# A change to a kernel

A Trainium2 kernel in Tile for eight cores. Each change is traced through the code before it is run; then its result is given, and at the end why.

## The inputs

From the reference program:

~~~python
D_MODEL = 2048
BATCH = 1
SEQ = 256
DEPTH = 1
N_META = 16
MIX_WIDTH = D_MODEL
POOL_WIDTH = MIX_WIDTH // 2
CONV_WIDTH = MIX_WIDTH - POOL_WIDTH
POOL_WINDOWS = (2, 4, 8, 16)
N_POOL_GROUPS = len(POOL_WINDOWS)
POOL_GROUP_DIM = POOL_WIDTH // N_POOL_GROUPS
CONV_HEADS = 8
CONV_KSIZE = 31
IN_WIDTH = POOL_WIDTH + 2 * CONV_WIDTH
PEER_HEADS = 8
PEER_NKEYS = 128
PEER_EXPERTS = PEER_NKEYS * PEER_NKEYS
PEER_QDIM = 256
PEER_HALF = PEER_QDIM // 2
PEER_TOPK = 16
PEER_ROWS = 16
RMS_EPS = 1e-6
LN_EPS = 1e-5
kernel_name = "hymba_pool_conformer_peer_block"
_drawn_inputs = setup_float32
def setup_float32(seed: int = 0) -> dict:
    key = jax.random.key(0)
    ks = jax.random.split(key, 20)
    f32 = jnp.float32
    D, L = D_MODEL, DEPTH
    def nrm(k, shape, scale):
        return jax.random.normal(k, shape, f32) * scale
    return {
        "x": nrm(ks[0], (BATCH, SEQ, D), 1.0),
        "meta_tokens": nrm(ks[1], (N_META, D), 1.0),
        "mix_norm_g": 1.0 + nrm(ks[2], (L, D), 0.02),
        "w_in": nrm(ks[3], (L, D, IN_WIDTH), D ** -0.5),
        "pool_w": nrm(ks[4], (L, N_POOL_GROUPS, POOL_GROUP_DIM, POOL_GROUP_DIM), POOL_GROUP_DIM ** -0.5),
        "pool_scale": 1.0 + nrm(ks[5], (L, POOL_WIDTH), 0.02),
        "conv_dw_w": nrm(ks[6], (L, CONV_KSIZE, CONV_WIDTH), CONV_KSIZE ** -0.5),
        "conv_dw_b": nrm(ks[7], (L, CONV_WIDTH), 0.02),
        "conv_ln_g": 1.0 + nrm(ks[8], (L, CONV_WIDTH), 0.02),
        "conv_ln_b": nrm(ks[9], (L, CONV_WIDTH), 0.02),
        "conv_pw_w": nrm(ks[10], (L, CONV_WIDTH, CONV_WIDTH), CONV_WIDTH ** -0.5),
        "conv_pw_b": nrm(ks[11], (L, CONV_WIDTH), 0.02),
        "w_out": nrm(ks[12], (L, MIX_WIDTH, D), MIX_WIDTH ** -0.5),
        "ffn_norm_g": 1.0 + nrm(ks[13], (L, D), 0.02),
        "peer_wq": nrm(ks[14], (L, D, PEER_HEADS * PEER_QDIM), D ** -0.5),
        "peer_keys": nrm(ks[15], (L, PEER_HEADS, 2, PEER_NKEYS, PEER_HALF), PEER_HALF ** -0.5),
        "peer_down": nrm(ks[16], (L, PEER_EXPERTS, D), D ** -0.5),
        "peer_up": nrm(ks[17], (L, PEER_EXPERTS, D), 0.5),
        "final_norm_g": 1.0 + nrm(ks[18], (D,), 0.02),
    }
def setup_float32(seed=0):
    import zlib
    import numpy as np
    out = dict(_drawn_inputs(seed))
    spreads = {}
    factors = {}
    for name, (base, spread) in spreads.items():
        noise = np.random.default_rng([zlib.crc32(name.encode()), seed]).standard_normal(out[name].shape)
        drawn = base * np.exp(spread * noise) if base else spread * noise
        out[name] = __import__('jax').numpy.asarray(drawn.astype(out[name].dtype))
    for name, factor in factors.items():
        out[name] = (out[name] * factor).astype(out[name].dtype)
    return out
def setup_inputs():
    return {k: jnp.asarray(v).astype(jnp.bfloat16) for k, v in setup_float32(0).items()}
~~~

## The kernel

This version passes the check below.

~~~python
from contextlib import ExitStack
from concourse import mybir
import concourse.bass as bass
BF = mybir.dt.bfloat16
F32 = mybir.dt.float32
U32 = mybir.dt.uint32
ALU = mybir.AluOpType
AF = mybir.ActivationFunctionType
AX = mybir.AxisListType
X8 = ("core_a", "core_b", "hbm")
RG = [list(range(8))]
P = 128
D = 2048
T = 256
NM = 16
TT = T + NM
RMS_EPS = 1e-6
LN_EPS = 1e-5
NEG = -3.0e38
DEPTH = 3
RING = 6
WQ_AT = (8, 9, 10, 11)
def input_shard_spec():
    return {
        "conv_dw_w": (None, None, X8),
        "conv_dw_b": (None, X8),
        "pool_scale": (None, X8),
        "conv_pw_w": (None, None, X8),
        "conv_pw_b": (None, X8),
        "w_out": (None, None, X8),
        "ffn_norm_g": (None, X8),
        "final_norm_g": (X8,),
        "peer_wq": (None, None, X8),
        "peer_keys": (None, X8, None, None, None),
        "peer_down": (None, X8, None),
        "peer_up": (None, X8, None),
    }
def kernel(tc, ins, outs):
    nc = tc.nc
    out = outs[0]
    pid = nc.partition_id()
    grp = pid // 2
    half = pid % 2
    SYNC = mybir.DependencyInfo(mybir.DependencyClass.Sync, mybir.DependencyReason.DATA)
    chain = []
    class Ordered:
        def __init__(self, eng):
            self.eng = eng
        def __getattr__(self, op):
            f = getattr(self.eng, op)
            def call(*args, **kw):
                return tc.keep_in_program_order(f(*args, **kw))
            return call
    pe, dve, act_, pool, sp = (Ordered(e) for e in (nc.tensor, nc.vector, nc.scalar, nc.gpsimd, nc.sync))
    act_.preload_act_table(AF.Silu)
    def load(dst, src, paced=True):
        i = sp.dma_start(out=dst, in_=src)
        if paced:
            if len(chain) >= DEPTH:
                tc.add_manual_dep(i.ins, chain[-DEPTH].ins.name, SYNC, reason="pace loads")
            chain.append(i)
        return i
    with tc.sbuf_pool(name="persist", bufs=1) as pp:
        def T1(shape, dt, name):
            return pp.tile(shape, dt, name=name)
        f1 = [T1([P, 8, 130], F32, f"f1_{a}") for a in range(2)]
        b1 = [T1([P, 8, 256], BF, f"b1_{a}") for a in range(2)]
        f3 = [T1([P, 8, 129], F32, f"f3_{a}") for a in range(2)]
        bk = [T1([P, 3, P], BF, f"bk_{a}") for a in range(2)]
        p1 = [T1([P, 130], F32, f"p1_{a}") for a in range(2)]
        p3 = p1
        p2 = [T1([P, 256], BF, f"p2_{a}") for a in range(2)]
        pk = [T1([48, P], BF, f"pk_{a}") for a in range(2)]
        V16 = lambda t: t[:].bitcast(BF)
        dT = T1([P, 8, 2048], F32, "dT")
        dTv = dT[:].rearrange("p k e -> p (k e)").bitcast(BF).rearrange("p (k e two) -> p k e two", k=8, two=2)
        gel = [T1([P, 2048], BF, f"gel{a}") for a in range(2)]
        act = [T1([P, 16, P], BF, f"act{a}") for a in range(2)]
        wq = T1([P, 16, 256], BF, "wq")
        keysT = T1([P, 2, P], F32, "keysT")
        h2t = T1([P, 2, 256], F32, "h2t")
        gfin = T1([P, 256], F32, "gfin")
        rs3 = T1([P, 2], F32, "rs3")
        ident = T1([P, P], BF, "ident")
        identf = T1([P, P], F32, "identf")
        onesf = T1([P, P], F32, "onesf")
        onesb = T1([P, 1], BF, "onesb")
        iota = T1([P, P], BF, "iota")
        mhalf = T1([P, 4], F32, "mhalf")
        pool.memset(mhalf[:], -0.5)
        def rsqrt(ap, n):
            pool.tensor_tensor(ap, ap, mhalf[:, 0:n], ALU.pow)
        with tc.collective(replica_groups=RG, sems=16,
                           shared_outs=[t[:] for t in f1 + b1 + f3 + bk]) as cc, ExitStack() as ctx:
            sems = list(cc.sems)
            sent = {}
            def gather(dst, src, k):
                sent[k] = dst, cc.remote_dma_broadcast_einops(dst, src, remote_sem=sems[k], repeat="R p f -> S p R f")
            def scatter(dst, src, k):
                sent[k] = dst, cc.remote_dma_broadcast_einops(dst, src, remote_sem=sems[k],
                                                              rearrange="R p S f -> S p R f")
            def arrive(k):
                dst, n = sent[k]
                cc.wait_inc(sems[k], n, acquire=[dst])
            ptp = ctx.enter_context(tc.psum_pool(name="ptp", bufs=2))
            with tc.psum_pool(name="pfl", bufs=2) as pfl, tc.psum_pool(name="pmm", bufs=4) as pmm:
                ring = []
                wqsrc = ins["peer_wq"][0].rearrange("(r p two) c -> p r (two c)", p=P, two=2)
                dnt = pp.tile([P, RING, 512], F32, name="dnt")
                evac = [0]
                late_loads = []
                def next_piece():
                    n = len(ring)
                    if n == 32:
                        return
                    if n in WQ_AT:
                        q = WQ_AT.index(n)
                        load(wq[:, 4 * q:4 * q + 4].rearrange("p (r two) c -> p r (two c)", two=2),
                             wqsrc[:, 2 * q:2 * q + 2])
                    i, b = n // 2, n % 2
                    load(dnt[:, n % RING, :].bitcast(BF), ins["peer_down"][0, i * P:(i + 1) * P, b * 1024:(b + 1) * 1024])
                    ring.append(n)
                def fill(cnt, engines="DA"):
                    for _ in range(cnt):
                        n = evac[0]
                        if n == 32:
                            return
                        evac[0] += 1
                        i, b = n // 2, n % 2
                        t = pfl.tile([P, 512], F32, name="tf")
                        for k in range(4):
                            pe.transpose(t[:, k * P:(k + 1) * P], dnt[:, n % RING, k * P:(k + 1) * P], identf[:])
                        src = t[:].rearrange("p (k e) -> p k e", k=4)
                        dst = dT[:, b * 4:(b + 1) * 4, i * P:(i + 1) * P]
                        if engines[n % len(engines)] == "A":
                            act_.copy(dst, src)
                        else:
                            dve.tensor_copy(dst, src)
                        next_piece()
                        if late_loads:
                            late_loads[0](2 if len(ring) < 32 else 4)
                def MM():
                    return pmm.tile([P, 512], F32, name="mm")
                def TP():
                    return ptp.tile([P, 1024], BF, name="tp")
                with tc.sbuf_pool(name="early", bufs=1) as ep:
                    def E1(shape, dt, name):
                        return ep.tile(shape, dt, name=name)
                    xt = [E1([P, D], BF, f"xt{a}") for a in range(2)]
                    mt = wq[0:NM, 0:8, :].rearrange("p a b -> p (a b)")
                    mt2 = E1([P, 256], BF, "mt2")
                    win = E1([P, 3, 16, P], BF, "win")
                    vr1 = E1([48, P], BF, "vr1")
                    vr2 = E1([22, P], BF, "vr2")
                    vcol = E1([P, 72], F32, "vcol")
                    wsrc = ins["w_in"][0].rearrange("(k p) c -> p k c", p=P)
                    rows = lambda ap, n: ap.rearrange("(a b) -> a b", a=n) if len(ap.shape) == 1 else ap
                    act_.dma_start(out=vr1[0:16, :], in_=rows(ins["mix_norm_g"][0], 16))
                    load(xt[0][:], ins["x"][0, 0:P, :], False)
                    act_.dma_start(out=vr1[16:47, :], in_=ins["conv_dw_w"][0])
                    act_.dma_start(out=vr1[47:48, :], in_=rows(ins["conv_dw_b"][0], 1))
                    load(mt2[:], ins["meta_tokens"][:, :].flatten().rearrange("(p f) -> p f", p=P), False)
                    load(mt, ins["meta_tokens"][:, :], False)
                    load(win[:, 1], wsrc[:, :, bass.ds(pid * P + 1024, P)], False)
                    load(win[:, 2], wsrc[:, :, bass.ds(pid * P + 2048, P)], False)
                    load(win[:, 0], wsrc[:, :, bass.ds(pid * P, P)], False)
                    load(xt[1][:], ins["x"][0, P:T, :], False)
                    def small_loads():
                        for r0, n, ap in ((0, 8, ins["conv_ln_g"][0]), (8, 8, ins["conv_ln_b"][0]),
                                          (16, 1, ins["pool_scale"][0]), (17, 1, ins["conv_pw_b"][0]),
                                          (18, 2, ins["ffn_norm_g"][0].rearrange("(p two) -> two p", two=2)), (20, 2, ins["final_norm_g"][:])):
                            pool.dma_start(out=vr2[r0:r0 + n, :], in_=rows(ap, n))
                    pwl = E1([P, 2, P], BF, "pwl")
                    pww = E1([P, 8, P], BF, "pww")
                    xo = E1([P, 2, 256], BF, "xo")
                    wo = E1([P, 16, 256], BF, "wo")
                    keyt = E1([P, 2, P], BF, "keyt")
                    load(pww[:], ins["conv_pw_w"][0].rearrange("(k p) c -> p k c", p=P))
                    load(pwl[:], ins["pool_w"][0, bass.ds(grp, 1), :, bass.ds(half * P, P)]
                         .rearrange("o (j p) c -> p (o j) c", p=P))
                    load(xo[:], ins["x"][0].rearrange("(a p) d -> p a d", p=P)[:, :, bass.ds(pid * 256, 256)])
                    load(keyt[:], ins["peer_keys"][0, 0].rearrange("q n d -> n q d"))
                    wosrc = ins["w_out"][0].rearrange("(k p) c -> p k c", p=P)
                    for q in range(4):
                        load(wo[:, 4 * q:4 * q + 4], wosrc[:, 4 * q:4 * q + 4])
                    pool.memset(onesf[:], 1.0)
                    pool.affine_select(out=identf[:], in_=onesf[:], compare_op=ALU.is_equal, fill=0.0, base=0,
                                            pattern=[[-1, P]], channel_multiplier=1)
                    pool.tensor_copy(ident[:], identf[:])
                    pool.memset(onesb[:], 1.0)
                    pool.iota(iota[:], pattern=[[1, P]], base=0, channel_multiplier=0,
                                   allow_small_or_imprecise_dtypes=True)
                    sel8 = E1([P, NM], F32, "sel8")
                    pool.memset(sel8[:], 1.0)
                    pool.affine_select(out=sel8[:], in_=sel8[:], compare_op=ALU.is_ge, fill=0.0, base=0,
                                            pattern=[[-8, NM]], channel_multiplier=1)
                    pool.affine_select(out=sel8[:], in_=sel8[:], compare_op=ALU.is_ge, fill=0.0, base=7,
                                            pattern=[[8, NM]], channel_multiplier=-1)
                    inv = E1([P, 4], F32, "inv")
                    for w in range(4):
                        pool.memset(inv[:, w:w + 1], 1.0 / (2 << w))
                    isel = E1([P, 1], F32, "isel")
                    pool.tensor_copy(isel[:], inv[:, bass.ds(grp, 1)])
                    small_loads()
                    tps = TP()
                    pe.transpose(tps[:, 0:48], vr1[:], ident[0:48, 0:48])
                    dve.tensor_copy(vcol[:, 0:48], tps[:, 0:48])
                    V = lambda c: vcol[:, c:c + 1]
                    ssq = E1([P, 3], F32, "ssq")
                    rc = E1([P, 3], F32, "rc")
                    dg = E1([P, TT], F32, "dg")
                    rstd = E1([P, TT], F32, "rstd")
                    xT = E1([P, 16, TT], BF, "xT")
                    dve.memset(rc[:, 2:3], 1.0)
                    pool.memset(dg[:, 0:NM], 0.0)
                    def stats(a):
                        if a == 0:
                            act_.activation(gel[1][:, 0:256], mt2[:], AF.Square, accum_out=ssq[:, 2:3])
                            act_.activation(gel[0][:, 0:D], xt[0][:], AF.Square, accum_out=ssq[:, 0:1])
                            pm_ = MM()
                            pe.matmul(pm_[0:NM, 0:1], sel8[:], ssq[:, 2:3], start=True, stop=True)
                            dve.tensor_scalar(rc[0:NM, 2:3], pm_[0:NM, 0:1], 1.0 / D, RMS_EPS, ALU.mult, ALU.add)
                            dve.tensor_scalar(rc[:, 0:1], ssq[:, 0:1], 1.0 / D, RMS_EPS, ALU.mult, ALU.add)
                            pool.tensor_tensor(rc[:, 0:3:2], rc[:, 0:3:2], mhalf[:, 0:2], ALU.pow)
                        else:
                            act_.activation(gel[0][:, 0:D], xt[1][:], AF.Square, accum_out=ssq[:, 1:2])
                            dve.tensor_scalar(rc[:, 1:2], ssq[:, 1:2], 1.0 / D, RMS_EPS, ALU.mult, ALU.add)
                            rsqrt(rc[:, 1:2], 1)
                    def spread(a):
                        if a == 0:
                            dve.tensor_scalar(dg[0:NM, 0:NM], identf[0:NM, 0:NM], rc[0:NM, 2:3], None, ALU.mult)
                        c0, c1 = (0, NM + P) if a == 0 else (NM + P, TT)
                        dve.tensor_scalar(dg[:, c1 - P:c1], identf[:], rc[:, a:a + 1], None, ALU.mult)
                        prs = MM()
                        pe.matmul(prs[:, 0:c1 - c0], onesf[:], dg[:, c0:c1], start=True, stop=True)
                        dve.tensor_copy(rstd[:, c0:c1], prs[:, 0:c1 - c0])
                    def transposes(a):
                        W = NM + P if a == 0 else P
                        per = 7 if a == 0 else 8
                        k0 = 0
                        while k0 < 16:
                            kn = min(per, 16 - k0)
                            t = TP()
                            for k in range(k0, k0 + kn):
                                o = (k - k0) * W
                                if a == 0:
                                    pe.transpose(t[:, o:o + NM], mt[:, k * P:(k + 1) * P], ident[0:NM, 0:NM])
                                    o += NM
                                pe.transpose(t[:, o:o + P], xt[a][:, k * P:(k + 1) * P], ident[:])
                            src = t[:, 0:kn * W].rearrange("p (k t) -> p k t", k=kn)
                            c0 = 0 if a == 0 else NM + P
                            dve.tensor_tensor(xT[:, k0:k0 + kn, c0:c0 + W], src,
                                                    vcol[:, k0:k0 + kn].unsqueeze(2).to_broadcast([P, kn, W]), ALU.mult)
                            k0 += kn
                    for _ in range(RING):
                        next_piece()
                    stats(0)
                    transposes(0)
                    spread(0)
                    diag = E1([P, 31, P], BF, "diag")
                    for k in range(31):
                        eng = nc.gpsimd if k % 3 else nc.vector
                        eng.tensor_scalar(diag[:, k, :], ident[:], V(16 + k), 0.5, ALU.mult, ALU.mult)
                    xgn = E1([P, TT], F32, "xgn")
                    xan = E1([P, TT], F32, "xan")
                    th = E1([P, TT], F32, "th")
                    glu = E1([P, 30 + TT], BF, "glu")
                    xp = E1([P, TT], F32, "xp")
                    S = E1([P, 4, TT], F32, "S")
                    sq = E1([P, T], BF, "sq")
                    pool.memset(glu[:, 0:30], 0.0)
                    def span(a):
                        return (0, NM + P) if a == 0 else (NM + P, TT)
                    def proj(a, j):
                        c0, c1 = span(a)
                        pj = MM()
                        for k in range(16):
                            pe.matmul(pj[:, 0:c1 - c0], win[:, j, k, :], xT[:, k, c0:c1], start=(k == 0), stop=(k == 15))
                        return pj[:, 0:c1 - c0]
                    def gated_unit(a, pa, pg):
                        c0, c1 = span(a)
                        dve.tensor_tensor(xgn[:, c0:c1], pg, rstd[:, c0:c1], ALU.mult)
                        act_.activation(th[:, c0:c1], xgn[:, c0:c1], AF.Tanh, scale=0.5)
                        dve.tensor_tensor(xan[:, c0:c1], pa, rstd[:, c0:c1], ALU.mult)
                        dve.scalar_tensor_tensor(glu[:, 30 + c0:30 + c1], th[:, c0:c1], 1.0, xan[:, c0:c1],
                                                 ALU.add, ALU.mult)
                    def pooled(a, pp_):
                        c0, c1 = span(a)
                        t0 = NM + a * P
                        dve.tensor_tensor(xp[:, c0:c1], pp_, rstd[:, c0:c1], ALU.mult)
                        sh, lo = 1, 0
                        for w in range(4):
                            src = xp[:] if w == 0 else S[:, w - 1, :]
                            lo += sh
                            b0 = max(lo, c0)
                            dve.tensor_tensor(S[:, w, b0:c1], src[:, b0:c1], src[:, b0 - sh:c1 - sh], ALU.add)
                            sh *= 2
                        dve.scalar_tensor_tensor(
                            V16(p1[a])[:, P:2 * P], S[:, bass.ds(grp, 1), t0:t0 + P].rearrange("p o t -> p (o t)"),
                            isel[:], xp[:, t0:t0 + P], ALU.mult, ALU.subtract)
                    def conv(a):
                        t0 = NM + a * P
                        pcv = MM()
                        for k in range(31):
                            pe.matmul(pcv[:, 0:P], diag[:, k, :], glu[:, t0 + k:t0 + k + P],
                                      start=(k == 0), stop=(k == 30))
                        return pcv
                    def send_conv(a, pcv):
                        pv = V16(p1[a])
                        act_.activation(pv[:, 0:P], pcv[:, 0:P], AF.Identity, bias=V(47))
                        act_.activation(sq[:, a * P:(a + 1) * P], pcv[:, 0:P], AF.Square, bias=V(47))
                        pst = MM()
                        pe.matmul(pst[:, 0:1], pv[:, 0:P], onesb[:], start=True, stop=True)
                        pe.matmul(pst[:, 1:2], sq[:, a * P:(a + 1) * P], onesb[:], start=True, stop=True)
                        dve.tensor_copy(p1[a][:, 128:130], pst[:, 0:2])
                        gather(f1[a][:], p1[a][:], a)
                    xres = E1([P, 2, T], BF, "xres")
                    def own_vectors():
                        tps = TP()
                        pe.transpose(tps[:, 0:22], vr2[:], ident[0:22, 0:22])
                        dve.tensor_copy(vcol[:, 48:70], tps[:, 0:22])
                        t = TP()
                        for q in range(2):
                            pe.transpose(t[:, q * P:(q + 1) * P], keyt[:, q, :], ident[:])
                        act_.copy(keysT[:], t[:, 0:256].rearrange("p (a b) -> p a b", a=2))
                        t = TP()
                        for dt in range(2):
                            for a in range(2):
                                pe.transpose(t[:, (dt * 2 + a) * P:(dt * 2 + a + 1) * P],
                                                    xo[:, a, dt:256:2], ident[:])
                        dve.tensor_copy(xres[:], t[:, 0:512].rearrange("p (a b) -> p a b", a=2))
                    def mix_stats(a):
                        arrive(a)
                        st = E1([P, 2], F32, f"st{a}")
                        dve.tensor_reduce(st[:], f1[a][:, :, 128:130].rearrange("p r s -> p s r"), AX.X, ALU.add)
                        mu = E1([P, 2], F32, f"mu{a}")
                        m2 = E1([P, 1], F32, f"m2{a}")
                        dve.tensor_scalar(mu[:], st[:], 1.0 / 1024, None, ALU.mult)
                        dve.scalar_tensor_tensor(m2[:], mu[:, 0:1], mu[:, 0:1], mu[:, 1:2], ALU.mult, ALU.subtract)
                        dve.tensor_scalar(mu[:, 1:2], m2[:], -1.0, LN_EPS, ALU.mult, ALU.add)
                        rsqrt(mu[:, 1:2], 1)
                        dg2 = E1([P, 2, P], F32, f"dg2{a}")
                        poolg = E1([P, 2, P], BF, f"poolg{a}")
                        dve.tensor_scalar(dg2[:, 0, :], identf[:], mu[:, 0:1], None, ALU.mult)
                        dve.tensor_copy(poolg[:], V16(f1[a])[:, bass.ds(grp * 2, 2), P:2 * P])
                        dve.tensor_scalar(dg2[:, 1, :], identf[:], mu[:, 1:2], None, ALU.mult)
                        pbc = MM()
                        pe.matmul(pbc[:, 0:256], onesf[:], dg2[:].rearrange("p a b -> p (a b)"), start=True, stop=True)
                        return poolg, pbc
                    def mix_pool(a, st):
                        pya = MM()
                        for j in range(2):
                            pe.matmul(pya[:, 0:P], pwl[:, j, :], st[0][:, j, :], start=(j == 0), stop=(j == 1))
                        act_.activation(p2[a][:, 0:P], pya[:, 0:P], AF.Copy, scale=V(64))
                    def mix_norm(a, st):
                        fb = V16(f1[a])
                        lnb = st[1][:, 0:256].rearrange("p (a b) -> p a b", a=2)
                        z = act[a][:].rearrange("p a b -> p (a b)").bitcast(F32).rearrange("p (r t) -> p r t", r=8)
                        cvn = gel[a][:, 0:1024].rearrange("p (r t) -> p r t", r=8)
                        for q in range(2):
                            r = slice(4 * q, 4 * q + 4)
                            dve.tensor_tensor(z[:, r], fb[:, r, 0:P], lnb[:, 0:1, :].to_broadcast([P, 4, P]), ALU.subtract)
                            dve.tensor_tensor(z[:, r], z[:, r], lnb[:, 1:2, :].to_broadcast([P, 4, P]), ALU.mult)
                            for rr in range(4 * q, 4 * q + 4):
                                act_.activation(cvn[:, rr], z[:, rr], AF.Silu, scale=V(48 + rr), bias=V(56 + rr))
                        return cvn
                    def mix_out(a, cvn):
                        pyb = MM()
                        for k in range(8):
                            pe.matmul(pyb[:, 0:P], pww[:, k, :], cvn[:, k, :], start=(k == 0), stop=(k == 7))
                        dve.tensor_scalar(p2[a][:, P:2 * P], pyb[:, 0:P], V(65), None, ALU.add)
                        gather(b1[a][:], p2[a][:], 2 + a)
                    xa0 = proj(0, 1)
                    xg0 = proj(0, 2)
                    gated_unit(0, xa0, xg0)
                    xp0 = proj(0, 0)
                    pcv0 = conv(0)
                    pooled(0, xp0)
                    stats(1)
                    send_conv(0, pcv0)
                    transposes(1)
                    spread(1)
                    xa1 = proj(1, 1)
                    xg1 = proj(1, 2)
                    gated_unit(1, xa1, xg1)
                    xp1 = proj(1, 0)
                    pooled(1, xp1)
                    pcv1 = conv(1)
                    own_vectors()
                    mix0 = mix_stats(0)
                    send_conv(1, pcv1)
                    h2own = E1([P, 2, T], F32, "h2own")
                    sqh = E1([P, 2, T], BF, "sqh")
                    def project(a):
                        arrive(2 + a)
                        cs = slice(a * P, (a + 1) * P)
                        pv = V16(p3[a])
                        ph = MM()
                        for dt in range(2):
                            pe.matmul(ph[:, dt * P:(dt + 1) * P], ident[:], xres[:, dt, cs], start=True, stop=False)
                            for k in range(16):
                                rhs = b1[a][:, k, 0:P] if k < 8 else b1[a][:, k - 8, P:2 * P]
                                pe.matmul(ph[:, dt * P:(dt + 1) * P], wo[:, k, dt:256:2], rhs, start=False, stop=(k == 15))
                        h2 = ph[:, 0:256].rearrange("p (a b) -> p a b", a=2)
                        act_.activation(sqh[:, :, cs], h2, AF.Square)
                        for dt in range(2):
                            dve.tensor_scalar(pv[:, dt * P:(dt + 1) * P], h2[:, dt], V(66 + dt), None, ALU.mult)
                        pst = MM()
                        for dt in range(2):
                            pe.matmul(pst[:, 0:1], sqh[:, dt, cs], onesb[:], start=(dt == 0), stop=(dt == 1))
                        dve.tensor_copy(p3[a][:, 128:129], pst[:, 0:1])
                        gather(f3[a][:], p3[a][:, 0:129], 4 + a)
                        act_.copy(h2own[:, :, cs], h2)
                        pr = MM()
                        for dt in range(2):
                            pe.transpose(pr[:, dt * P:(dt + 1) * P], h2own[:, dt, cs], identf[:])
                        act_.copy(h2t[:, a, :].rearrange("p (c two) -> p two c", two=2),
                                  pr[:, 0:256].rearrange("p (two c) -> p two c", two=2))
                    st0 = mix0
                    cvn0 = mix_norm(0, st0)
                    mix_pool(0, st0)
                    fill(4, "D")
                    mix_out(0, cvn0)
                    fill(2, "A")
                    st1 = mix_stats(1)
                    cvn1 = mix_norm(1, st1)
                    mix_pool(1, st1)
                    fill(3, "D")
                    mix_out(1, cvn1)
                    act_.preload_act_table(AF.Gelu)
                    fill(2, "A")
                    dg9 = E1([P, 2, P], F32, "dg9")
                    for dt in range(2):
                        dve.tensor_scalar(dg9[:, dt, :], identf[:], V(68 + dt), None, ALU.mult)
                    pg9 = MM()
                    pe.matmul(pg9[:, 0:256], onesf[:], dg9[:].rearrange("p a b -> p (a b)"), start=True, stop=True)
                    act_.copy(gfin[:], pg9[:, 0:256])
                    fill(2, "DA")
                    project(0)
                    fill(3, "DA")
                    project(1)
                    fill(4, "DA")
                with tc.sbuf_pool(name="late", bufs=1, reuse_waits="tile") as lp:
                    def L1(shape, dt, name):
                        return lp.tile(shape, dt, name=name)
                    ups = [L1([P, D], BF, f"up{i}") for i in range(16)]
                    up_pieces = iter([(i, b) for i in range(16) for b in range(2)])
                    def load_ups(n):
                        for _ in range(n):
                            i, b = next(up_pieces, (None, None))
                            if i is not None:
                                load(ups[i][:, b * 1024:(b + 1) * 1024],
                                     ins["peer_up"][0, i * P:(i + 1) * P, b * 1024:(b + 1) * 1024])
                    late_loads.append(load_ups)
                    hg = lambda a, k: V16(f3[a])[:, k // 2, (k % 2) * P:(k % 2 + 1) * P]
                    def scores(a):
                        arrive(4 + a)
                        st3 = L1([P, 1], F32, f"st3{a}")
                        dve.tensor_reduce(st3[:], f3[a][:, :, 128:129].rearrange("p r s -> p s r"), AX.X, ALU.add)
                        dve.tensor_scalar(rs3[:, a:a + 1], st3[:], 1.0 / D, RMS_EPS, ALU.mult, ALU.add)
                        rsqrt(rs3[:, a:a + 1], 1)
                        qT = lp.tile([P, 2, P], F32, name="qT")
                        pq = MM()
                        for q in range(2):
                            for k in range(16):
                                pe.matmul(pq[:, q * P:(q + 1) * P], wq[:, k, q * P:(q + 1) * P], hg(a, k),
                                                 start=(k == 0), stop=(k == 15))
                        act_.copy(qT[:], pq[:, 0:256].rearrange("p (a b) -> p a b", a=2))
                        s = L1([P, 2, P], F32, f"s{a}")
                        ps = MM()
                        for q in range(2):
                            pe.matmul(ps[:, q * P:(q + 1) * P], qT[:, q, :], keysT[:, q, :], start=True, stop=True)
                        act_.activation(s[:], ps[:, 0:256].rearrange("p (q n) -> p q n", q=2), AF.Copy,
                                             scale=rs3[:, a:a + 1])
                        return s
                    def top16(vals, idx, src, tmp):
                        dve.max(out=vals[:, 0:8], in_=src)
                        dve.match_replace(tmp, vals[:, 0:8], src, NEG)
                        dve.max(out=vals[:, 8:16], in_=tmp)
                        dve.max_index(idx[:, 0:8], vals[:, 0:8], src)
                        dve.max_index(idx[:, 8:16], vals[:, 8:16], tmp)
                    pack = [L1([P, 3, 16], BF, f"pack{a}") for a in range(2)]
                    v = [L1([P, 2, 16], F32, f"v{a}") for a in range(2)]
                    vi = [L1([P, 2, 16], U32, f"vi{a}") for a in range(2)]
                    work = L1([P, 256], F32, "work")
                    def lists(a, s):
                        s2 = work[:].rearrange("p (q n) -> p q n", q=2)
                        for q in range(2):
                            top16(v[a][:, q], vi[a][:, q], s[:, q], s2[:, q])
                    def route(a):
                        tv = L1([P, 16], F32, f"tv{a}")
                        pos = L1([P, 16], U32, f"pos{a}")
                        cand = lp.tile([P, 256], F32, name="cand")
                        cand2 = work
                        dve.tensor_tensor(cand[:].rearrange("p (i j) -> p i j", i=16),
                                          v[a][:, 0, :].unsqueeze(2).to_broadcast([P, 16, 16]),
                                          v[a][:, 1, :].unsqueeze(1).to_broadcast([P, 16, 16]), ALU.add)
                        top16(tv[:], pos[:], cand[:], cand2[:])
                        nm = L1([P, 1], F32, f"nm{a}")
                        dve.tensor_scalar(nm[:], tv[:, 0:1], -0.5, None, ALU.mult)
                        ex = L1([P, 16], F32, f"ex{a}")
                        act_.activation(ex[:], tv[:], AF.Tanh, scale=0.5, bias=nm[:])
                        den = L1([P, 16], F32, f"den{a}")
                        sm = L1([P, 1], F32, f"sm{a}")
                        vif = L1([P, 2, 16], BF, f"vif{a}")
                        ji = L1([P, 2, 16], U32, f"ji{a}")
                        jf = L1([P, 2, 16], BF, f"jf{a}")
                        eq = work[:].bitcast(BF).rearrange("p (q i j) -> p q i j", q=2, i=16)
                        dve.tensor_copy(vif[:], vi[a][:])
                        dve.tensor_scalar(ji[:, 0, :], pos[:], 4, None, ALU.logical_shift_right)
                        dve.tensor_scalar(ji[:, 1, :], pos[:], 15, None, ALU.bitwise_and)
                        dve.tensor_copy(jf[:], ji[:])
                        for q in range(2):
                            dve.tensor_tensor(eq[:, q], jf[:, q].unsqueeze(2).to_broadcast([P, 16, 16]),
                                              iota[:, 0:16].unsqueeze(1).to_broadcast([P, 16, 16]), ALU.is_equal)
                            dve.tensor_tensor(eq[:, q], eq[:, q],
                                              vif[:, q].unsqueeze(1).to_broadcast([P, 16, 16]), ALU.mult)
                            with nc.allow_low_precision("indices below 128 are exact"):
                                dve.tensor_reduce(pack[a][:, q, :], eq[:, q], AX.X, ALU.add)
                        dve.tensor_scalar(den[:], ex[:], -1.0, 1.0, ALU.mult, ALU.add)
                        dve.reciprocal(den[:], den[:])
                        dve.scalar_tensor_tensor(ex[:], ex[:], 1.0, den[:], ALU.add, ALU.mult, accum_out=sm[:])
                        dve.reciprocal(sm[:], sm[:])
                        dve.tensor_scalar(pack[a][:, 2, :], ex[:], sm[:], None, ALU.mult)
                    def send_routes(a):
                        t = TP()
                        pe.transpose(t[0:48, 0:P], pack[a][:].rearrange("p v k -> p (v k)"), ident[:])
                        dve.tensor_copy(pk[a][:], t[0:48, 0:P])
                        n = 0
                        for w in range(3):
                            n += cc.remote_dma_broadcast_einops(bk[a][:, w, :], pk[a][w * 16:(w + 1) * 16, :],
                                                                remote_sem=sems[6 + a], repeat="R k t -> S (R k) t")
                        sent[6 + a] = bk[a][:], n
                    GSs = wq[:].rearrange("p (a s h) t -> p a s (h t)", a=2, s=8)
                    def gates_mine(a):
                        arrive(6 + a)
                        mine = L1([P, 3, 16], F32, f"mine{a}")
                        dve.tensor_copy(mine[:], bk[a][:, :, bass.ds(pid * 16, 16)])
                        return mine
                    def gates(a, mine, t4):
                        GSv = GSs[:, a].rearrange("p s (i t) -> p s i t", t=16)
                        A = lp.tile([P, 4, P], BF, name="A")
                        B = lp.tile([P, 4, P], BF, name="B")
                        pg = MM()
                        for u in range(4):
                            tt = t4 * 4 + u
                            dve.tensor_scalar(A[:, u, :], iota[:], mine[:, 0, tt:tt + 1], mine[:, 2, tt:tt + 1],
                                              ALU.is_equal, ALU.mult)
                            (dve if u < 2 else pool).tensor_scalar(B[:, u, :], iota[:], mine[:, 1, tt:tt + 1], None,
                                                                  ALU.is_equal)
                            pe.matmul(pg[:, u * P:(u + 1) * P], B[:, u, :], A[:, u, :], start=True, stop=True)
                        act_.copy(GSv[:, :, :, t4 * 4:(t4 + 1) * 4].rearrange("p s i u -> p u s i"),
                                  pg[:].rearrange("p (u s i) -> p u s i", u=4, s=8))
                    def send_gates(a):
                        scatter(V16(f1[a])[:, :, 0:256], GSs[:, a], 8 + a)
                    def hidden(a, j, part=None):
                        if part != 1:
                            hidden.ph = MM()
                        ph = hidden.ph
                        for k in range(0 if part != 1 else 8, 16 if part != 0 else 8):
                            pe.matmul(ph[:], hg(a, k), dTv[:, k // 2, j * 512:(j + 1) * 512, k % 2], start=(k == 0), stop=(k == 15))
                        if part != 0:
                            act_.activation(gel[a][:, j * 512:(j + 1) * 512], ph[:], AF.Gelu, scale=rs3[:, a:a + 1])
                    def gated(a):
                        arrive(8 + a)
                        G = V16(f1[a])[:, :, 0:256].rearrange("p r (i t) -> p i r t", t=16)
                        for b in range(2):
                            t = TP()
                            for i in range(8):
                                ii = b * 8 + i
                                pe.transpose(t[:, i * P:(i + 1) * P], gel[a][:, ii * P:(ii + 1) * P], ident[:])
                            for h in range(2):
                                dve.tensor_tensor(
                                    act[a][:, b * 8 + h * 4:b * 8 + h * 4 + 4].rearrange("p i (r t) -> p i r t", t=16),
                                    t[:, h * 512:(h + 1) * 512].rearrange("p (i r t) -> p i r t", i=4, t=16),
                                    G[:, b * 8 + h * 4:b * 8 + h * 4 + 4], ALU.mult)
                    s0 = scores(0)
                    lists(0, s0)
                    hidden(0, 0)
                    s1 = scores(1)
                    route(0)
                    hidden(1, 0)
                    send_routes(0)
                    lists(1, s1)
                    fill(3, "A")
                    hidden(0, 1)
                    mine0 = gates_mine(0)
                    gates(0, mine0, 0)
                    fill(2, "A")
                    gates(0, mine0, 1)
                    fill(1, "A")
                    hidden(1, 1, 0)
                    gates(0, mine0, 2)
                    hidden(1, 1, 1)
                    gates(0, mine0, 3)
                    send_gates(0)
                    route(1)
                    fill(4, "A")
                    hidden(0, 2)
                    send_routes(1)
                    hidden(1, 2)
                    fill(3, "A")
                    mine1 = gates_mine(1)
                    gates(1, mine1, 0)
                    fill(2, "A")
                    gates(1, mine1, 1)
                    fill(32, "A")
                    hidden(0, 3, 0)
                    gates(1, mine1, 2)
                    hidden(0, 3, 1)
                    gates(1, mine1, 3)
                    send_gates(1)
                    hidden(1, 3)
                    gated(0)
                    fin = [act[a][:].rearrange("p i t -> p (i t)") for a in range(2)]
            with tc.psum_pool(name="pup", bufs=6, reuse_waits="tile") as pu:
                acc = [[pu.tile([P, 512], F32, name="u", tag="u") for c in range(4)] for a in range(2)]
                def up(a, i0=0, i1=16):
                    for i in range(i0, i1):
                        for c in range(4):
                            pe.matmul(acc[a][c][:], act[a][:, i, :], ups[i][:, c * 512:(c + 1) * 512],
                                      start=(i == 0), stop=(i == 15))
                def partials(a):
                    RS = gel[a][:].rearrange("p (s d) -> p s d", s=8)
                    for c in range(4):
                        if c % 2:
                            act_.copy(gel[a][:, c * 512:(c + 1) * 512], acc[a][c][:])
                        else:
                            dve.tensor_copy(gel[a][:, c * 512:(c + 1) * 512], acc[a][c][:])
                    scatter(b1[a][:], RS, 10 + a)
                def combine(a):
                    arrive(10 + a)
                    psm = pu.tile([P, 512], F32, name="u", tag="u")
                    for r in range(8):
                        pe.matmul(psm[:, 0:256], ident[:], b1[a][:, r, :], start=(r == 0), stop=(r == 7))
                    dve.tensor_tensor(h2t[:, a, :], psm[:, 0:256], h2t[:, a, :], ALU.add)
                    act_.activation(gel[a][:, 0:256], h2t[:, a, :], AF.Square, accum_out=p3[a][:, 128:129])
                    dve.tensor_tensor(V16(p3[a])[:, 0:256], h2t[:, a, :], gfin[:], ALU.mult)
                    gather(f3[a][:], p3[a][:, 0:129], 12 + a)
                def finish(a):
                    arrive(12 + a)
                    st9 = pp.tile([P, 1], F32, name=f"st9{a}")
                    dve.tensor_reduce(st9[:], f3[a][:, :, 128:129].rearrange("p r s -> p s r"), AX.X, ALU.add)
                    dve.tensor_scalar(st9[:], st9[:], 1.0 / D, RMS_EPS, ALU.mult, ALU.add)
                    rsqrt(st9[:], 1)
                    for b in range(2):
                        src = V16(f3[a])[:, b * 4:(b + 1) * 4, 0:256]
                        dst = fin[a][:, b * 1024:(b + 1) * 1024].rearrange("p (r d) -> p r d", r=4)
                        if b:
                            act_.activation(dst, src, AF.Copy, scale=st9[:])
                        else:
                            dve.tensor_scalar(dst, src, st9[:], None, ALU.mult)
                        (act_ if b else sp).dma_start(
                            out=out[0, a * P:(a + 1) * P, b * 1024:(b + 1) * 1024], in_=fin[a][:, b * 1024:(b + 1) * 1024])
                up(0)
                partials(0)
                gated(1)
                up(1, 0, 8)
                combine(0)
                up(1, 8, 16)
                finish(0)
                partials(1)
                combine(1)
                finish(1)
~~~

## The check

Each version is built for the chip and then run in the instruction-level simulator with its race detector on. The run must end, and the outputs must be finite and agree with the reference within bounds. A version can fail by a data race, a semaphore race, a deadlock, NaN or inf, wrong values, a read of memory that it has not written, or a refusal by the build. The simulator fills memory that was never written with NaN and refuses most reads of bytes that still belong to an earlier tile. Tile gives a tile its slot at its first write; tiles of one tag take their slots in the order in which the code first writes them, while other ready work may be reordered; a deadlock over slots is found when the kernel is built.

## Change 1, to the kernel above

~~~diff
--- before.py
+++ after.py
@@ -120,19 +120,26 @@
                     i, b = n // 2, n % 2
                     load(dnt[:, n % RING, :].bitcast(BF), ins["peer_down"][0, i * P:(i + 1) * P, b * 1024:(b + 1) * 1024])
                     ring.append(n)
-                def fill(cnt, engines="DA"):
+                def fill(cnt, engines="DA", defer=False):
+                    todo = []
                     for _ in range(cnt):
                         n = evac[0]
                         if n == 32:
-                            return
+                            break
                         evac[0] += 1
                         i, b = n // 2, n % 2
                         t = pfl.tile([P, 512], F32, name="tf")
                         for k in range(4):
                             pe.transpose(t[:, k * P:(k + 1) * P], dnt[:, n % RING, k * P:(k + 1) * P], identf[:])
-                        src = t[:].rearrange("p (k e) -> p k e", k=4)
-                        dst = dT[:, b * 4:(b + 1) * 4, i * P:(i + 1) * P]
-                        if engines[n % len(engines)] == "A":
+                        todo.append((t[:].rearrange("p (k e) -> p k e", k=4),
+                                     dT[:, b * 4:(b + 1) * 4, i * P:(i + 1) * P], engines[n % len(engines)]))
+                        if not defer:
+                            drain(todo)
+                    return todo
+                def drain(todo):
+                    while todo:
+                        src, dst, eng = todo.pop(0)
+                        if eng == "A":
                             act_.copy(dst, src)
                         else:
                             dve.tensor_copy(dst, src)
@@ -146,6 +153,13 @@
                 with tc.sbuf_pool(name="early", bufs=1) as ep:
                     def E1(shape, dt, name):
                         return ep.tile(shape, dt, name=name)
+                    junk = E1([P, 256], BF, "junk")
+                    dve.memset(junk[:], 0.0)
+                    def warm(n):
+                        t = MM()
+                        for _ in range(n):
+                            pe.matmul(t[:, 0:256], junk[:, 0:P], junk[:], start=True, stop=True)
+                    warm(18)
                     xt = [E1([P, D], BF, f"xt{a}") for a in range(2)]
                     mt = wq[0:NM, 0:8, :].rearrange("p a b -> p (a b)")
                     mt2 = E1([P, 256], BF, "mt2")
@@ -234,7 +248,7 @@
                         prs = MM()
                         pe.matmul(prs[:, 0:c1 - c0], onesf[:], dg[:, c0:c1], start=True, stop=True)
                         dve.tensor_copy(rstd[:, c0:c1], prs[:, 0:c1 - c0])
-                    def transposes(a):
+                    def transposes(a, between=None):
                         W = NM + P if a == 0 else P
                         per = 7 if a == 0 else 8
                         k0 = 0
@@ -247,6 +261,9 @@
                                     pe.transpose(t[:, o:o + NM], mt[:, k * P:(k + 1) * P], ident[0:NM, 0:NM])
                                     o += NM
                                 pe.transpose(t[:, o:o + P], xt[a][:, k * P:(k + 1) * P], ident[:])
+                            if between:
+                                between()
+                                between = None
                             src = t[:, 0:kn * W].rearrange("p (k t) -> p k t", k=kn)
                             c0 = 0 if a == 0 else NM + P
                             dve.tensor_tensor(xT[:, k0:k0 + kn, c0:c0 + W], src,
@@ -305,15 +322,17 @@
                             pe.matmul(pcv[:, 0:P], diag[:, k, :], glu[:, t0 + k:t0 + k + P],
                                       start=(k == 0), stop=(k == 30))
                         return pcv
-                    def send_conv(a, pcv):
+                    def send_conv_begin(a, pcv):
                         pv = V16(p1[a])
                         act_.activation(pv[:, 0:P], pcv[:, 0:P], AF.Identity, bias=V(47))
                         act_.activation(sq[:, a * P:(a + 1) * P], pcv[:, 0:P], AF.Square, bias=V(47))
-                        pst = MM()
-                        pe.matmul(pst[:, 0:1], pv[:, 0:P], onesb[:], start=True, stop=True)
-                        pe.matmul(pst[:, 1:2], sq[:, a * P:(a + 1) * P], onesb[:], start=True, stop=True)
-                        dve.tensor_copy(p1[a][:, 128:130], pst[:, 0:2])
-                        gather(f1[a][:], p1[a][:], a)
+                        def end():
+                            pst = MM()
+                            pe.matmul(pst[:, 0:1], pv[:, 0:P], onesb[:], start=True, stop=True)
+                            pe.matmul(pst[:, 1:2], sq[:, a * P:(a + 1) * P], onesb[:], start=True, stop=True)
+                            dve.tensor_copy(p1[a][:, 128:130], pst[:, 0:2])
+                            gather(f1[a][:], p1[a][:], a)
+                        return end
                     xres = E1([P, 2, T], BF, "xres")
                     def own_vectors():
                         tps = TP()
@@ -352,17 +371,16 @@
                         for j in range(2):
                             pe.matmul(pya[:, 0:P], pwl[:, j, :], st[0][:, j, :], start=(j == 0), stop=(j == 1))
                         act_.activation(p2[a][:, 0:P], pya[:, 0:P], AF.Copy, scale=V(64))
-                    def mix_norm(a, st):
+                    def mix_norm(a, st, q):
                         fb = V16(f1[a])
                         lnb = st[1][:, 0:256].rearrange("p (a b) -> p a b", a=2)
                         z = act[a][:].rearrange("p a b -> p (a b)").bitcast(F32).rearrange("p (r t) -> p r t", r=8)
                         cvn = gel[a][:, 0:1024].rearrange("p (r t) -> p r t", r=8)
-                        for q in range(2):
-                            r = slice(4 * q, 4 * q + 4)
-                            dve.tensor_tensor(z[:, r], fb[:, r, 0:P], lnb[:, 0:1, :].to_broadcast([P, 4, P]), ALU.subtract)
-                            dve.tensor_tensor(z[:, r], z[:, r], lnb[:, 1:2, :].to_broadcast([P, 4, P]), ALU.mult)
-                            for rr in range(4 * q, 4 * q + 4):
-                                act_.activation(cvn[:, rr], z[:, rr], AF.Silu, scale=V(48 + rr), bias=V(56 + rr))
+                        r = slice(4 * q, 4 * q + 4)
+                        dve.tensor_tensor(z[:, r], fb[:, r, 0:P], lnb[:, 0:1, :].to_broadcast([P, 4, P]), ALU.subtract)
+                        dve.tensor_tensor(z[:, r], z[:, r], lnb[:, 1:2, :].to_broadcast([P, 4, P]), ALU.mult)
+                        for rr in range(4 * q, 4 * q + 4):
+                            act_.activation(cvn[:, rr], z[:, rr], AF.Silu, scale=V(48 + rr), bias=V(56 + rr))
                         return cvn
                     def mix_out(a, cvn):
                         pyb = MM()
@@ -371,24 +389,38 @@
                         dve.tensor_scalar(p2[a][:, P:2 * P], pyb[:, 0:P], V(65), None, ALU.add)
                         gather(b1[a][:], p2[a][:], 2 + a)
                     xa0 = proj(0, 1)
+                    warm(6)
                     xg0 = proj(0, 2)
                     gated_unit(0, xa0, xg0)
+                    warm(6)
                     xp0 = proj(0, 0)
                     pcv0 = conv(0)
                     pooled(0, xp0)
                     stats(1)
-                    send_conv(0, pcv0)
-                    transposes(1)
                     spread(1)
+                    transposes(1, send_conv_begin(0, pcv0))
                     xa1 = proj(1, 1)
                     xg1 = proj(1, 2)
                     gated_unit(1, xa1, xg1)
                     xp1 = proj(1, 0)
+                    mix0 = mix_stats(0)
+                    pcv1 = conv(1)
+                    cvn0 = mix_norm(0, mix0, 0)
+                    end1 = send_conv_begin(1, pcv1)
+                    mix_norm(0, mix0, 1)
                     pooled(1, xp1)
-                    pcv1 = conv(1)
+                    end1()
+                    mix_pool(0, mix0)
+                    todo = fill(2, "DA", True)
+                    mix_out(0, cvn0)
+                    drain(todo)
                     own_vectors()
-                    mix0 = mix_stats(0)
-                    send_conv(1, pcv1)
+                    fill(2, "DA")
+                    mix1 = mix_stats(1)
+                    cvn1 = mix_norm(1, mix1, 0)
+                    mix_norm(1, mix1, 1)
+                    mix_pool(1, mix1)
+                    todo = fill(2, "DA", True)
                     h2own = E1([P, 2, T], F32, "h2own")
                     sqh = E1([P, 2, T], BF, "sqh")
                     def project(a):
@@ -416,28 +448,18 @@
                             pe.transpose(pr[:, dt * P:(dt + 1) * P], h2own[:, dt, cs], identf[:])
                         act_.copy(h2t[:, a, :].rearrange("p (c two) -> p two c", two=2),
                                   pr[:, 0:256].rearrange("p (two c) -> p two c", two=2))
-                    st0 = mix0
-                    cvn0 = mix_norm(0, st0)
-                    mix_pool(0, st0)
-                    fill(4, "D")
-                    mix_out(0, cvn0)
-                    fill(2, "A")
-                    st1 = mix_stats(1)
-                    cvn1 = mix_norm(1, st1)
-                    mix_pool(1, st1)
-                    fill(3, "D")
+                    project(0)
                     mix_out(1, cvn1)
+                    drain(todo)
                     act_.preload_act_table(AF.Gelu)
-                    fill(2, "A")
+                    fill(4, "DA")
                     dg9 = E1([P, 2, P], F32, "dg9")
                     for dt in range(2):
                         dve.tensor_scalar(dg9[:, dt, :], identf[:], V(68 + dt), None, ALU.mult)
                     pg9 = MM()
                     pe.matmul(pg9[:, 0:256], onesf[:], dg9[:].rearrange("p a b -> p (a b)"), start=True, stop=True)
                     act_.copy(gfin[:], pg9[:, 0:256])
-                    fill(2, "DA")
-                    project(0)
-                    fill(3, "DA")
+                    fill(4, "DA")
                     project(1)
                     fill(4, "DA")
                 with tc.sbuf_pool(name="late", bufs=1, reuse_waits="tile") as lp:
@@ -574,6 +596,7 @@
                                     act[a][:, b * 8 + h * 4:b * 8 + h * 4 + 4].rearrange("p i (r t) -> p i r t", t=16),
                                     t[:, h * 512:(h + 1) * 512].rearrange("p (i r t) -> p i r t", i=4, t=16),
                                     G[:, b * 8 + h * 4:b * 8 + h * 4 + 4], ALU.mult)
+                    load_ups(6)
                     s0 = scores(0)
                     lists(0, s0)
                     hidden(0, 0)
~~~

### Trace

1. The diff, hunk by hunk.
 - `fill` gains `defer`. Transposes into `tf` (pool `pfl`, 2 slots) are split from evacuation, which moves to `drain`; `next_piece` and `late_loads` go with it.
 - New tile `junk` [128,256] bf16, `warm(n)` writing an `mm` tile (pool `pmm`, 4 slots), and `warm(18)`.
 - `transposes` gains a callback `between`, called after the first group of PE transposes.
 - `send_conv` becomes `send_conv_begin`, returning `end`, which holds the two statistics matmuls, the copy to `p1` and the gather on semaphore index `a`.
 - `mix_norm` takes `q` instead of looping over both halves.
 - The main sequence is reordered: `warm(6)` twice, `spread(1)` before `transposes(1)`, and `mix_stats(0)`, `mix_norm(0, ..)`, `mix_pool(0)`, `mix_out(0)` before `own_vectors()`.
 - `project(0)` precedes `mix_out(1, cvn1)`; fill counts change.
 - `load_ups(6)` precedes `scores(0)`.

2. Deferred fill. Could a load overwrite a `dnt` slot whose transpose has not been issued? Six pieces are loaded first. `fill(2, "DA", True)` transposes pieces 0 and 1, then `drain` copies piece 0 and loads piece 6 into slot 6 % 6 = 0, then piece 1 and piece 7 into slot 1. Each load follows, in program order, the transpose that read its slot, so Tile adds the WAR wait. The two held `tf` tiles exactly fill `pfl`, and both deferred calls drain before another `fill`. In the non-deferred case `drain(todo)` runs each trip and empties the list, as the old loop did.

3. Fill totals. Before the late pool: 2+2+2+4+4+4 = 18 pieces (20 previously). `hidden(0, 0)` needs row blocks 0 to 3, pieces 0 to 7. `hidden(0, 1)` follows `fill(3)`, so 21 against the 16 needed. `hidden(0, 2)` comes after 18+3+2+1+4 = 28 against 24. `fill(32)` finishes the rest before `hidden(0, 3, 0)`. Every column of `dT` is written before it is read.

4. Warm-up operands. `junk` is fully written by `dve.memset(junk[:], 0.0)` before PE reads it. The matmul is [128 x 128] by [128 x 256] bf16 into 256 fp32 columns, 1 KiB inside a 2 KiB bank, with `start=True`. No reader of the tile exists, so it is released after its last matmul. Legal and harmless to values.

5. PSUM slots around the reorder. At most `xa0`, one warm tile and `xg0` are live first; `gated_unit` frees two. Later `xp1`, `mix0`'s `pbc` and `pcv1` are live together: three of four. `end1()` takes its `pst` after `send_conv_begin` has read `pcv1` and after `pooled(1, xp1)`. In `project(0)` at most the tiles `ph`, `pst`, `pr` are live with no other `mm` tile held, since `mix_norm(1, mix1, 1)` has finished with the second `pbc`. No slot cycle appears.

6. Space. `junk` adds 512 bytes per partition to "early". Summing "early" gives about 71.3 KB before it, so about 71.8 KB after it. "late" has sixteen `ups` of 4096 bytes (65,536) plus about 9.4 KB of `s`, `qT`, `work`, `cand`, `A`, `B` and small tiles, about 75 KB over the same base. The passing code already fits the larger pool, so the growth is covered.

7. Callback in `transposes(1, send_conv_begin(0, pcv0))`. The argument is evaluated first, so both activations that fill `p1[0]` and `sq` are issued before the transposes. `between()` then issues `end`, once. The gather on semaphore 0 is therefore recorded in `sent[0]` before `mix_stats(0)` calls `arrive(0)`. `spread(1)` reads `rc[:, 1:2]`, written by `stats(1)` just before. This closes. `end1()` likewise precedes `mix_stats(1)`.

8. Moved reads of `vcol`. Who writes columns 48 to 69? The early copy is `dve.tensor_copy(vcol[:, 0:48], tps[:, 0:48])`, columns 0 to 47 only. The other is in `own_vectors`: `dve.tensor_copy(vcol[:, 48:70], tps[:, 0:22])`. No other line writes `vcol`.
 The new order is `mix0 = mix_stats(0)`, `pcv1 = conv(1)`, `cvn0 = mix_norm(0, mix0, 0)`, `end1 = ...`, `mix_norm(0, mix0, 1)`, `pooled`, `end1()`, `mix_pool(0, mix0)`, `fill`, `mix_out(0, cvn0)`, `drain(todo)`, and only then `own_vectors()`.
 First trip of `mix_norm(0, mix0, 0)`: `rr = 0` reads `V(48)` as scale and `V(56)` as bias. Middle, `rr = 3`: `V(51)`, `V(59)`. Last of the second call, `rr = 7`: `V(55)`, `V(63)`. Then `mix_pool` reads `V(64)` and `mix_out` reads `V(65)`. All ten or more columns are unwritten at those points.

9. Could Tile reorder `own_vectors` ahead? Dependencies follow program order, so the later copy becomes a write after these reads and must wait for them. ACT is also held to program order by `Ordered`. In the previous order `own_vectors()` stood before `mix_stats(0)` and every `mix_norm`, so the reads were covered. Here they are not, on any schedule.
 The bytes belong to `vcol`, and nothing else occupied that early space, so they hold the NaN fill. The Trainium skill's ScalarE page gives ACTIVATE as `func(scale * in + bias)`, so a NaN scale would spread through `cvn`.

10. Remaining places. `project(0)` reads `V(66 + dt)` and `xres` after `own_vectors`, and `mix_out(0)` has set `sent[2]` before `arrive(2)`. `load_ups(6)` uses the already defined iterator, and its waits on early tiles involve work issued earlier. Both close.

11. Weighing. Slots, space, semaphores and the ring close. The read of `vcol[:, 48:66]` before its only writer is certain on every schedule. It should be met first at the first `AF.Silu` activation for half 0, as a read of never-written memory; NaN on the way is the same fault's other face.

Verdict before the run: it reads memory that it has not written, or goes out of bounds (chance of passing: 3 in 100).

### Result

The version read memory that it had not written, or went out of bounds.

~~~text
concourse.bass_interp.WorkerFailure: Worker process crashed during simulation: 1 (exit code 1), 2 (exit code 1), 3 (exit code 1), 4 (exit code 1), 5 (exit code 1), 6 (exit code 1), 7 (exit code 1), 8 (exit code 1)
Worker 1 raised RuntimeError: Attempt to read data for sbuf tensor vcol_179 (id: 44) accessed memory that's uninitialized
(The other workers' errors are in this exception's `raised`, and on stderr.)
~~~

## Trying a fix

Steps 8 and 9 found this fault: the message's vcol_179 is the `vcol` tile, whose columns 48 to 69 `own_vectors()` alone fills. Its transpose and copy must precede `mix_norm(0, mix0, 0)`; placing the call before `mix_stats(0)` also covers `mix_pool` and `mix_out`.

~~~diff
--- before.py
+++ after.py
@@ -404,4 +404,5 @@
                     gated_unit(1, xa1, xg1)
                     xp1 = proj(1, 0)
+                    own_vectors()
                     mix0 = mix_stats(0)
                     pcv1 = conv(1)
@@ -415,5 +416,4 @@
                     mix_out(0, cvn0)
                     drain(todo)
-                    own_vectors()
                     fill(2, "DA")
                     mix1 = mix_stats(1)
~~~

Columns 48 to 69 are now written before the first `V(48)`, and `xres` and `keysT` still precede their readers. The call takes three `tp` tiles in two slots, each emptied by a copy with no later dependency, and no `mm` slot. Tile sizes stay the same. The remaining risk is a second fault hidden behind the first, in the reordered sends or the early `load_ups(6)`; their orders and counts close on recount. Chance of passing: 90 in 100.

The patched version passed the check.

The run confirms that the call placed before `mix_stats(0)` cures the fault, and that neither the sends nor `load_ups(6)` hid a second one that the simulator detects; the patched version was not run on a chip. The patch gives up only the late place of `own_vectors()`, behind the half-0 mixing. Right after `pcv1 = conv(1)` would also precede the first `V(48)`, but no run tested that.

## Why change 1 failed

The rule comes from the check: a read of bytes that were never written, as an activation's scale or bias here, is refused. Tile keeps a later write behind the reads that precede it in program order, so a writer placed late in the code cannot serve them. Before the change, `own_vectors()` stood ahead of `mix0 = mix_stats(0)` and protected these lines.

A chip would be harmed too (not run): by the code, scale and bias would be whatever bytes lay there, not the layer-norm, pool and bias parameters.

The trace in hindsight. The verdict before the run was right. Step 8 decided it, by listing both writers of `vcol` and following the columns read before `own_vectors()`; step 9 closed the escape by reordering. Both hold.

One clause of step 3 is false: `fill(32)` does not finish the rest. From 28 pieces, `fill(3, "A")` reaches 31 and the `fill(2, "A")` after `gates(1, mine1, 0)` takes the last one, so `fill(32, "A")` finds nothing left; that every column of `dT` is written before it is read still holds. The 18 pieces before the late pool, 21 at `hidden(0, 1)` and 28 at `hidden(0, 2)` agree with the code.

Step 8 leaves its count loose; it is 18 columns, 48 to 65. The message confirms the tile, but not the instruction that step 11 expects first. The patched version keeps the fills, warm-up matmuls, callback and `load_ups(6)`, so its pass supports the conclusions of steps 2 to 7 and 10 as far as the simulator checks, apart from that clause.

To carry over. When a reordering moves readers ahead of a helper that fills part of a shared tile, list every writer of that tile by column range and check that each range read is written earlier in program order.
